# A change to a kernel

A Trainium2 kernel in raw Bass. Each change is traced through the code before it is run; then its result is given, and at the end why.

## The reference

~~~python
import jax, jax.numpy as jnp
from jax import lax
import numpy as np
D_MODEL = 2048
BATCH = 1
SEQ = 256
DEPTH = 1
D_MIX = D_MODEL
D_CONF = D_MIX // 2
D_SC = D_MIX - D_CONF
CONF_KERNEL = 31
SC_KERNEL = 3
D_IN_PROJ = 2 * D_CONF + 3 * D_SC
PEER_HEADS = 8
N_KEYS = 128
N_EXPERTS = N_KEYS * N_KEYS
D_KEY = 256
D_HALF = D_KEY // 2
TOPK_HALF = 16
TOPK = 16
TOKEN_BLOCK = 128
LN_EPS = 1e-5
DEEPNORM_ALPHA = (2.0 * DEPTH) ** 0.25
DEEPNORM_BETA = (8.0 * DEPTH) ** -0.25
kernel_name = 'hybrid_conformer_shortconv_peer_layer'
def layer_norm(x, g, b):
    xf = x.astype(jnp.float32)
    mu = jnp.mean(xf, axis=-1, keepdims=True)
    var = jnp.mean(jnp.square(xf - mu), axis=-1, keepdims=True)
    y = (xf - mu) * lax.rsqrt(var + LN_EPS) * g.astype(jnp.float32) + b.astype(jnp.float32)
    return y.astype(x.dtype)
def causal_depthwise_conv(x, w, b):
    k, c = w.shape
    y = lax.conv_general_dilated(
        x, w[:, None, :].astype(x.dtype), window_strides=(1,), padding=[(k - 1, 0)],
        dimension_numbers=('NWC', 'WIO', 'NWC'), feature_group_count=c)
    return y + b
def peer_block(x_tok, w_q, sub_keys, peer_u, peer_v):
    t = x_tok.shape[0]
    q = (x_tok @ w_q).reshape(t, PEER_HEADS, 2, D_HALF)
    s = jnp.einsum('thpc,hpnc->thpn', q, sub_keys).astype(jnp.float32)
    s1, i1 = lax.top_k(s[:, :, 0], TOPK_HALF)
    s2, i2 = lax.top_k(s[:, :, 1], TOPK_HALF)
    cand = (s1[..., :, None] + s2[..., None, :]).reshape(t, PEER_HEADS, TOPK_HALF * TOPK_HALF)
    top_s, ci = lax.top_k(cand, TOPK)
    e1 = jnp.take_along_axis(i1, ci // TOPK_HALF, axis=-1)
    e2 = jnp.take_along_axis(i2, ci % TOPK_HALF, axis=-1)
    experts = e1 * N_KEYS + e2
    g = jax.nn.softmax(top_s, axis=-1)
    u_sel = peer_u[experts]
    act = jax.nn.gelu(jnp.einsum('td,thkd->thk', x_tok, u_sel), approximate=False)
    coef = act * g.astype(act.dtype)
    v_sel = peer_v[experts]
    return jnp.einsum('thk,thkd->td', coef, v_sel)
def setup_inputs(seed: int = 0) -> dict:
    key = jax.random.key(seed)
    ks = jax.random.split(key, 20)
    f32 = jnp.float32
    L = DEPTH
    def nrm(k, shape, scale):
        return jax.random.normal(k, shape, f32) * scale
    return {
        'x': jax.random.normal(ks[0], (BATCH, SEQ, D_MODEL), f32),
        'w_in': nrm(ks[1], (L, D_MODEL, D_IN_PROJ), D_MODEL ** -0.5),
        'b_in': nrm(ks[2], (L, D_IN_PROJ), 0.02),
        'conf_conv_w': nrm(ks[3], (L, CONF_KERNEL, D_CONF), CONF_KERNEL ** -0.5),
        'conf_conv_b': nrm(ks[4], (L, D_CONF), 0.02),
        'conf_ln_g': 1.0 + nrm(ks[5], (L, D_CONF), 0.02),
        'conf_ln_b': nrm(ks[6], (L, D_CONF), 0.02),
        'sc_conv_w': nrm(ks[7], (L, SC_KERNEL, D_SC), SC_KERNEL ** -0.5),
        'sc_conv_b': nrm(ks[8], (L, D_SC), 0.02),
        'w_out': nrm(ks[9], (L, D_MIX, D_MODEL), D_MIX ** -0.5 * DEEPNORM_BETA),
        'b_out': nrm(ks[10], (L, D_MODEL), 0.02),
        'ln1_g': 1.0 + nrm(ks[11], (L, D_MODEL), 0.02),
        'ln1_b': nrm(ks[12], (L, D_MODEL), 0.02),
        'w_q': nrm(ks[13], (L, D_MODEL, PEER_HEADS * D_KEY), D_MODEL ** -0.5),
        'sub_keys': nrm(ks[14], (L, PEER_HEADS, 2, N_KEYS, D_HALF), D_HALF ** -0.5),
        'peer_u': nrm(ks[15], (L, N_EXPERTS, D_MODEL), D_MODEL ** -0.5),
        'peer_v': nrm(ks[16], (L, N_EXPERTS, D_MODEL), DEEPNORM_BETA),
        'ln2_g': 1.0 + nrm(ks[17], (L, D_MODEL), 0.02),
        'ln2_b': nrm(ks[18], (L, D_MODEL), 0.02),
    }
def reference(x, w_in, b_in, conf_conv_w, conf_conv_b, conf_ln_g, conf_ln_b,
              sc_conv_w, sc_conv_b, w_out, b_out, ln1_g, ln1_b,
              w_q, sub_keys, peer_u, peer_v, ln2_g, ln2_b):
    splits = [D_CONF, 2 * D_CONF, 2 * D_CONF + D_SC, 2 * D_CONF + 2 * D_SC]
    for l in range(DEPTH):
        h = x @ w_in[l] + b_in[l]
        a_val, a_gate, sc_b, sc_c, sc_h = jnp.split(h, splits, axis=-1)
        a = a_val * jax.nn.sigmoid(a_gate)
        a = causal_depthwise_conv(a, conf_conv_w[l], conf_conv_b[l])
        a = jax.nn.silu(layer_norm(a, conf_ln_g[l], conf_ln_b[l]))
        s = sc_b * causal_depthwise_conv(sc_c * sc_h, sc_conv_w[l], sc_conv_b[l])
        y = jnp.concatenate([a, s], axis=-1) @ w_out[l] + b_out[l]
        x = layer_norm(DEEPNORM_ALPHA * x + y, ln1_g[l], ln1_b[l])
        x_blocks = x.reshape(-1, TOKEN_BLOCK, D_MODEL)
        wq_l, sk_l, u_l, v_l = w_q[l], sub_keys[l], peer_u[l], peer_v[l]
        f = lax.map(lambda xb: peer_block(xb, wq_l, sk_l, u_l, v_l), x_blocks)
        f = f.reshape(x.shape)
        x = layer_norm(DEEPNORM_ALPHA * x + f, ln2_g[l], ln2_b[l])
    return x
_drawn_inputs = setup_inputs
def setup_inputs(seed=0):
    import zlib
    import numpy as np
    out = dict(_drawn_inputs(seed))
    spreads = {}
    factors = {'conf_ln_g': 2.901, 'conf_ln_b': 3.508, 'sc_conv_b': 2.734, 'ln2_g': 2.826, 'ln2_b': 2.842}
    for name, (base, spread) in spreads.items():
        noise = np.random.default_rng([zlib.crc32(name.encode()), seed]).standard_normal(out[name].shape)
        drawn = base * np.exp(spread * noise) if base else spread * noise
        out[name] = __import__('jax').numpy.asarray(drawn.astype(out[name].dtype))
    for name, factor in factors.items():
        out[name] = (out[name] * factor).astype(out[name].dtype)
    return out
~~~

## The kernel

This version passes the check below. Parts that the changes do not touch are left out, as marked.

~~~python
import concourse.bass as bass
from concourse import mybir
from contextlib import ExitStack
P = 128
T = 256
TB = T // P
D = 2048
KT = D // P
HALF = KT // 2
CONF_TILES = 8
SC_TILES = 8
TAPS = 31
SC_TAPS = 3
HEADS = 8
TOPK = 16
N_KEYS = 128
DCH = 512
NCH = D // DCH
GROUP = 4
GROUPS = N_KEYS // GROUP
# ... lines 21 to 27 stand in the diff
FRACTION = 0x007FFFFF
ONE = 0x3F800000
ALPHA = 2.0 ** 0.25
EPS = 1e-5
RAW = 4
# ... lines 33 to 37 left out
U_OUT = U_SC + 3 * 2 * SC_TILES
U_Q = U_OUT + NCH * HALF
U_UP = U_Q + 2 * 2 * HEADS
U_DOWN = U_UP + 2 * N_KEYS
U_END = U_DOWN + 2 * NCH * GROUPS
# ... lines 43 to 45 left out
U_ROUTED = U_UP + 40
GATE0 = 20
GATE_STEP = 3
COEF0_AT = 122
LAST = 4
G_LAST = GROUPS - LAST
U_LAST = U_DOWN + 2 * NCH * G_LAST
def gate_tile(m):
    return GATE0 + GATE_STEP * m
def gated_tokens(c):
    return BATCH * len([m for m in range(NB) if gate_tile(m) <= c])
def coef_slot(g):
    return g % 2 if g <= G_LAST else 2 + g - G_LAST - 1
def down_unit(g, j):
    if g < G_LAST:
        return U_DOWN + 2 * NCH * g + 2 * j
# ... lines 62 to 69 stand in the diff
PC_LG = PC_CB + CONF_TILES
PC_LB = PC_LG + CONF_TILES
PC_SW = PC_LB + CONF_TILES
PC_SB = PC_SW + SC_TILES * SC_TAPS
PC_END = PC_SB + SC_TILES
def build(nc, x_t, x_nat, w_in, w_out, w_q, u_w, v_w, params, sub_keys, b_out, ln1_g, ln1_b, ln2_g, ln2_b, out):
# ... lines 76 to 79 left out
    u32 = mybir.dt.uint32
# ... lines 81 to 85 left out
    with ctx:
        def sb(name, shape, dt, where=ctx):
            return where.enter_context(nc.sbuf_tensor(name, shape, dt))
        def sem(name):
            return ctx.enter_context(nc.semaphore(name))
# ... lines 91 to 93 left out
        stats = sb("stats", [P, TB, NCH, 6], f32)
        mv = sb("mv", [P, TB, 2], f32)
        rstd = sb("rstd", [P, TB, 1], f32)
        neg_mean = sb("neg_mean", [P, TB, 1], f32)
        iota_t = sb("iota_t", [P, N_KEYS, INNER], f16)
        tab1 = sb("tab1", [P, T], f16)
        tab2 = sb("tab2", [P, T], f16)
# ... lines 101 to 115 stand in the diff
        early = ExitStack()
        mix_hi = sb("mix_hi", [P, KT, T], f32r, early)
        mix_lo = sb("mix_lo", [P, KT, T], f32r, early)
# ... lines 119 to 133 left out
        iota = sb("iota", [P, P], f32, early)
        ident = sb("ident", [P, P], f32, early)
# ... lines 136 to 154 left out
        sel = sb("sel", [P, 3, TB, HEADS, TOPK], f32, route)
        ssum = sb("ssum", [P, TB, HEADS], f32, route)
        gate = sb("gate", [P, T], f32, route)
        gate_e = sb("gate_e", [P, T], u32, route)
        gate_m = sb("gate_m", [P, T], u32, route)
        gate_r = sb("gate_r", [P, T], f32, route)
        route.close()
        x1_place = ExitStack()
        sb("x1_pad", [P, 112, T], f32, x1_place)
# ... lines 164 to 173 stand in the diff
        def parts_of(u):
# ... lines 175 to 182 stand in the diff
            .rearrange("p (t w e) -> p w e t", t=BATCH, w=PARTS, e=N_KEYS)
        def gate_part(w, e0, e1):
            return gate_psum[:, w, e0:e1, :]
        def tile_pair(c):
            return hid[:, c, :]
# ... lines 188 to 190 left out
        def v_bank(j, b):
            return bank[(2 + 2 * j + b) % 8]
        USED0, GLU0, S0, TAPS0 = 1, 2, 2, 1
        raw_in = [sem(f"raw_in{i}") for i in range(RAW)]
        hi_done = sem("hi_done")
        lo_done = [sem(f"lo_done{i}") for i in range(SPLIT)]
        used = sem("used")
# ... lines 198 to 227 left out
        ln_var = sem("ln_var")
# ... lines 229 to 234 left out
        x1_out = sem("x1_out")
# ... lines 236 to 243 left out
        sel_done = sem("sel_done")
        sel_tr = sem("sel_tr")
        tabs_copied = sem("tabs_copied")
        tabs_done = sem("tabs_done")
        gelu_done = sem("gelu_done")
# ... lines 249 to 253 left out
        g_done = sem("g_done")
# ... lines 255 to 257 left out
        chi_done = sem("chi_done")
        clo_done = sem("clo_done")
        ln2_in = sem("ln2_in")
        ln2_rstd = sem("ln2_rstd")
        neg_done = sem("neg_done")
        normed = sem("normed")
        pool_ln = sem("pool_ln")
# ... lines 265 to 274 stand in the diff
            engine.wait_ge(lo_done[slot], u - slot + SPLIT)
        def vector_takes(u):
            if u < U_CONV:
                return True
            if U_Q <= u < U_ROUTED:
                return False
            return u >= U_ROUTED or u % 2 == 0
        @block.sync
        def _(sp):
            def load(slot, src, u=None):
                if u is not None:
                    wait_lo(sp, u - RAW, slot)
                sp.dma_start(raw[:, slot, :], src).then_inc(raw_in[slot], 16)
            def load_x(c):
                sp.dma_start(xt_raw[:, 4 * c:4 * c + 4, :], x_t[:, 4 * c:4 * c + 4, :]).then_inc(xt_in[c], 16)
# ... lines 290 to 297 left out
            def stream(src, base, first, end):
                with sp.Fori(first // RAW, end // RAW) as i:
                    for s in range(RAW):
                        load(s, src[RAW * i + s], base + RAW * i + s)
            stream(w_in, 0, RAW, 4 * RAW)
            sp.dma_start(acc[:, :, :], x_nat.rearrange("(b p) d -> p b d", p=P)).then_inc(xn_in, 16)
            stream(w_in, 0, 4 * RAW, 7 * RAW)
            sp.dma_start(bo[:, :], b_out.to_broadcast([P, D])).then_inc(bo_in, 16)
            stream(w_in, 0, 7 * RAW, 10 * RAW)
            sp.dma_start(keys[:, :], sub_keys).then_inc(keys_in, 16)
            stream(w_in, 0, 10 * RAW, U_OUT)
            stream(w_out, U_OUT, 0, U_Q - U_OUT)
            for dst, src in ((ln_g, ln1_g), (ln_b, ln1_b)):
                sp.dma_start(dst, src.to_broadcast([P, D])).then_inc(ln1_in, 16)
            stream(w_q, U_Q, 0, 2 * RAW)
            sp.wait_ge(x1_done, TB * NCH)
            sp.dma_start(x1_dram.rearrange("b p d -> p b d"), acc[:, :, :]).then_inc(x1_out, 16)
# ... lines 315 to 328 stand in the diff
                        u = down_unit(g, j) + h
                        load(u % RAW, v_w[2 * NCH * g + 2 * j + h], u)
            for n, (b, d) in enumerate(LN2_VECTOR):
                sp.wait_ge(fin, n + 1)
                sp.dma_start(out[b * P:(b + 1) * P, d * DCH:(d + 1) * DCH],
                             res[:, b, d * DCH:(d + 1) * DCH]).then_inc(out_done, 16)
            sp.wait_ge(out_done, 16 * NCH * TB)
        @block.gpsimd
        def _(pool):
            nc.gpsimd.iota(iota[:, :], [[1, P]], base=0, channel_multiplier=0,
                           allow_small_or_imprecise_dtypes=True).then_inc(iota_done, 1)
# ... lines 340 to 342 left out
            nc.gpsimd.memset(ident[:, :], 0.0).then_inc(pool_done, 1)
# ... lines 344 to 347 left out
            nc.gpsimd.affine_select(out=ident[:, :], in_=ident[:, :], compare_op=ALU.not_equal, fill=1.0,
                                    base=0, pattern=[[-1, P]], channel_multiplier=1).then_inc(pool_done, 1)
            def stream_rest(first, end):
                assert first % RAW == 0 and end % RAW == 0
                with pool.Fori(first // RAW, end // RAW) as i:
                    for s in range(RAW):
                        if not vector_takes(end - RAW + s):
                            pool.wait_ge(hi_done, RAW * i + s + 1)
                            nc.gpsimd.tensor_tensor(w_lo[s][:, :], raw[:, s, :], w_hi[s][:, :].bitcast(f32),
                                                    ALU.subtract).then_inc(lo_done[s], SPLIT)
            first_loop = -(-U_CONV // RAW) * RAW
            for u in range(U_CONV, first_loop):
                if not vector_takes(u):
                    pool.wait_ge(hi_done, u + 1)
                    nc.gpsimd.tensor_tensor(w_lo[u % SPLIT][:, :], raw[:, u % RAW, :],
# ... lines 363 to 369 stand in the diff
                pool.wait_ge(normed, 2 * n + 2)
                nc.gpsimd.tensor_tensor(res[:, b, sl], res[:, b, sl], ln2g[:, sl], ALU.mult).then_inc(pool_ln, 1)
                pool.wait_ge(pool_ln, n + 1)
                nc.gpsimd.tensor_tensor(res[:, b, sl], res[:, b, sl], ln2b[:, sl], ALU.add).then_inc(fin_pool, 1)
        @block.scalar
        def _(act):
# ... lines 376 to 382 stand in the diff
            def x_hi(c):
                act.wait_ge(xt_in[c], 16)
                nc.scalar.activation(xt_hi[:, 4 * c:4 * c + 4, :], xt_raw[:, 4 * c:4 * c + 4, :],
                                     ACT.Copy).then_inc(xhi_done, 1)
            hi(0, 0)
# ... lines 388 to 456 left out
            def scores_out(t):
                act.wait_ge(s_ready, t + 1)
                nc.scalar.activation(s_all[:, t, :], bank[6 + t % 2][:, 0:T], ACT.Copy).then_inc(s_copied, 1)
            for t in range(2 * HEADS):
# ... lines 461 to 464 left out
                act.wait_ge(used, USED0 + u + 2)
                if t >= 2:
                    act.wait_ge(s_ready, t - 1)
                nc.scalar.activation(q_t[t % 2][:, :], bank[4 + t % 2][:, 0:T], ACT.Copy).then_inc(qt_done, 1)
                hi(u + HLEAD + 1, u + HLEAD + 1)
# ... lines 470 to 488 stand in the diff
                    act.wait_ge(g_folded, m)
                nc.scalar.activation(gtmp[:, 0:e, :], gate_part(0, 0, e), ACT.Copy).then_inc(g_copied, 1)
            def coef_hi(g):
                act.wait_ge(g_folded, NB)
                if GROUP * (g + 1) > GATE0:
                    act.wait_ge(hid_done, GROUP * (g + 1) - GATE0)
                if g == 1:
                    act.wait_ge(used, USED0 + U_DOWN)
# ... lines 497 to 505 stand in the diff
                if c == 0:
                    scores_out(2 * HEADS - 1)
                if c == EXP_AT:
                    act.wait_ge(rt_exp_in, 1)
                    nc.scalar.activation(sel[:, 2], sel[:, 2], ACT.Exp).then_inc(rt_exp, 1)
                if c == SEL_AT:
# ... lines 512 to 541 stand in the diff
                    n_normed += 1
            for n, (b, d) in enumerate(LN2_POOL):
                act.wait_ge(fin_pool, n + 1)
                act.dma_start(out[b * P:(b + 1) * P, d * DCH:(d + 1) * DCH],
                              res[:, b, d * DCH:(d + 1) * DCH]).then_inc(out_done, 16)
        @block.vector
        def _(dve):
            tt = nc.vector.tensor_tensor
            ts = nc.vector.tensor_scalar
            stt = nc.vector.scalar_tensor_tensor
            def lo(u, slot_u):
# ... lines 553 to 601 left out
            def chunk_stats(b, d, added, x_in):
                dve.wait_ge(ln_chain, added)
                return link(nc.vector.bn_stats(stats[:, b, d, :], x_in(b, d)))
            def moments(b):
                dve.wait_ge(ln_chain, chain[0])
                dve.wait_ge(ln_chain, link(nc.vector.bn_aggr(mv[:, b, :],
                                                             stats[:, b, :, :].rearrange("p c s -> p (c s)"))))
                nc.vector.tensor_scalar_add(mv[:, b, 1:2], mv[:, b, 1:2], EPS).then_inc(ln_var, 1)
            def inverse(b, count):
                dve.wait_ge(ln_std, count)
                return link(nc.vector.reciprocal(rstd[:, b, :], rstd[:, b, :]))
# ... lines 613 to 867 left out
            def onehot1(m):
                t0 = BATCH * m
# ... lines 870 to 874 left out
            def onehot2(m):
                t0 = BATCH * m
                if m:
                    dve.wait_ge(g_done, m)
                tt(oh2g[:, :, 0, :, :], all_keys, keys_of(tab2, t0), ALU.is_equal).then_inc(oh2_eq, 1)
            def gated(m):
                t0 = BATCH * m
                dve.wait_ge(oh2_eq, m + 1)
                for w in (1, 0):
                    if w == 0:
                        dve.wait_ge(oh2_done, PARTS * m + 1)
                    tt(oh2g[:, :, w, :, :], oh2g[:, :, 0, :, :], keys_of(gate_t[:, w], t0),
                       ALU.mult).then_inc(oh2_done, 1)
            def gates_in(m):
                e = gate_tile(m)
                sl = slice(BATCH * m, BATCH * (m + 1))
                dve.wait_ge(g_copied, 2 * m + 2)
                stt(hid[:, e:N_KEYS, sl], gate_part(1, e, N_KEYS), 1.0 / LOWER, hid[:, e:N_KEYS, sl],
                    ALU.mult, ALU.add).then_inc(g_added, 1)
# ... lines 894 to 912 stand in the diff
            for c in range((U_ROUTED - LEAD - U_UP) // 2, N_KEYS):
                u = U_UP + 2 * c + LEAD
                at = (c - GATE0) % GATE_STEP
                m = (c - GATE0) // GATE_STEP + 1
                if u >= U_ROUTED:
                    lo(u, u)
# ... lines 919 to 922 left out
                if c > GATE0 and m < NB and at == 2:
                    onehot2(m)
                if u + 1 >= U_ROUTED:
                    lo(u + 1, u + 1)
                if c > GATE0 and m < NB and at == 2:
# ... lines 928 to 937 stand in the diff
                if u == U_DOWN:
# ... lines 939 to 953 stand in the diff
                scale(b, d, ln2b[:, :], needs, fin, x2_in, res)
            def rstd_out():
# ... lines 956 to 986 stand in the diff
            def stationary_unit(u, slot_u, half, dst, x_ready=None):
                wait_lo(pe, u, slot_u)
                hi_w, lo_w = w_hi[slot_u % SPLIT], w_lo[slot_u % SPLIT]
                for k in range(HALF):
                    kk = HALF * half + k
                    if x_ready and k % 4 == 0:
                        pe.wait_ge(x_ready, kk // 4 + 1)
                    sl = slice(k * P, (k + 1) * P)
                    st, en = half == 0 and k == 0, half == 1 and k == HALF - 1
# ... lines 996 to 998 left out
                i.then_inc(used, 1)
# ... lines 1000 to 1017 left out
            def out_units(u0, k0, d, first, last):
                whole = not (last and d == NCH - 1)
                for n, blocks in [(n, [0, 1]) for n in range(4)] if whole else [(n, [b]) for b in (0, 1) for n in range(4)]:
                    wait_lo(pe, u0 + n, u0 + n)
                    hi_w, lo_w = w_hi[(u0 + n) % SPLIT], w_lo[(u0 + n) % SPLIT]
                    for k in range(2):
# ... lines 1024 to 1028 left out
                        st, en = first and n == 0 and k == 0, last and n == 3 and k == 1
                        w1, w2 = hi_w[:, k * DCH:(k + 1) * DCH], lo_w[:, k * DCH:(k + 1) * DCH]
                        for b in blocks:
                            a1, a2 = mix_hi[:, kk, b * P:(b + 1) * P], mix_lo[:, kk, b * P:(b + 1) * P]
                            dst = y_banks[d][b][:, :]
# ... lines 1034 to 1062 left out
            def scores(t):
# ... lines 1064 to 1066 left out
                for b in range(TB):
                    i = mm(bank[6 + t % 2][:, b * P:(b + 1) * P], q_t[t % 2][:, b * P:(b + 1) * P],
                           keys[:, N_KEYS * t:N_KEYS * (t + 1)], start=True, stop=True)
                i.then_inc(s_ready, 1)
# ... lines 1071 to 1077 stand in the diff
            for n in range(X1_HALF, TB * NCH):
                transpose_x1(n)
            pe.wait_ge(x1lo_done, 8)
            stationary_unit(U_Q + 1, U_Q + 1, 1, bank[4][:, 0:T])
            for t in range(1, 2 * HEADS):
                u = U_Q + 2 * t
# ... lines 1084 to 1088 left out
            pe.wait_ge(qt_done, 2 * HEADS - 1)
# ... lines 1090 to 1125 left out
            with pe.Fori(1, NB // 2) as i:
                gate_round(i, False)
            with pe.Fori((GATE0 + GATE_STEP * NB) // 2, N_KEYS // 2) as i:
                for r in range(2):
                    up(2 * i + r, r)
# ... lines 1131 to 1179 stand in the diff
    import concourse.bacc as _bacc
    from concourse import mybir as _mybir
    from concourse.bass_utils import run_bass_kernel_spmd as _run
# ... lines 1183 to 1191 left out
    v_w = a["peer_v"][0].reshape(N_KEYS, GROUPS, 2, 2, NCH, DCH).transpose(1, 4, 2, 0, 3, 5)
# ... lines 1193 to 1214 left out
    for name, value in laid.items():
        value = _np.ascontiguousarray(value)
        arrays[f"in_{name}_dram"] = value
        args.append(nc.dram_tensor(f"in_{name}_dram", value.shape, _mybir.dt.from_np(value.dtype),
                                   kind="ExternalInput").ap())
    args.append(nc.dram_tensor("out_dram", _OUT_SHAPE[1:], _mybir.dt.float32, kind="ExternalOutput").ap())
# ... lines 1221 to 1223 left out
~~~

## The check

Each version is built for the chip and then run in the instruction-level simulator with its race detector on. The run must end, and the outputs must be finite and agree with the reference within bounds. A version can fail by a data race, a semaphore race, a deadlock, NaN or inf, wrong values, a read of memory that it has not written, or a refusal by the build. The simulator fills memory that was never written with NaN and refuses most reads of bytes that still belong to an earlier tile.

## Change 1, to the kernel above

~~~diff
--- before.py
+++ after.py
@@ -21,7 +21,16 @@
 BATCH = 8
 INNER = 2
 OUTER = BATCH // INNER
-NB = T // BATCH
+SPARSE = 64
+TD = T - SPARSE
+NB = TD // BATCH
+HALVES = P // SPARSE
+PICKS = HEADS * TOPK // HALVES
+ROWS = 4
+PICKS_IN = 16
+PART_OF_TILE = 6
+STAGE = 12
+STORED = 4
 PARTS = 2
 LOWER = 2.0 ** 11
 EXPONENT = 0x7F800000
@@ -62,8 +71,11 @@
     return U_LAST + 2 * LAST * j + 2 * (g - G_LAST)
 X1_ORDER = [(0, 0), (0, 1), (0, 2), (1, 0), (1, 1), (0, 3), (1, 2), (1, 3)]
 X1_HALF = 5
-LN2_VECTOR = [(0, 0), (0, 1), (0, 2), (0, 3), (1, 0), (1, 1), (1, 2)]
-LN2_POOL = [(1, 3)]
+FOLD_AT = {2: 0, 6: 1}
+LN2_VECTOR = [(1, 0), (1, 1), (0, 0), (0, 1), (0, 2)]
+LN2_POOL = [(1, 2), (1, 3), (0, 3)]
+def pick_unit(k):
+    return U_DOWN + 14 + (U_LAST - U_DOWN - 16) * k // PICKS
 PC_B = 0
 PC_CW = PC_B + 2 * CONF_TILES + 3 * SC_TILES
 PC_CB = PC_CW + CONF_TILES * TAPS
@@ -101,15 +113,16 @@
         gate_p = sb("gate_p", [P, T], bf16)
         gate_t = sb("gate_t", [P, PARTS, T], f16)
         oh1 = sb("oh1", [P, OUTER, N_KEYS, INNER], bf16)
+        def coefs(name, where):
+            return [sb(f"{name}_{part}", [P, GROUP, P], f32r, where) for part in ("hi", "lo", "both")]
         down0 = ExitStack()
-        c_pairs = [[sb("c_hi0", [P, GROUP, T], f32r, down0), sb("c_lo0", [P, GROUP, T], f32r, down0)]]
+        c_sets = [coefs("c0", down0)]
         down0.close()
         gtmp = sb("gtmp", [P, N_KEYS, BATCH], f32)
         oh2g = sb("oh2g", [P, OUTER, PARTS, N_KEYS, INNER], f16)
         down1 = ExitStack()
-        for i in (1, 2):
-            c_pairs.append([sb(f"c_hi{i}", [P, GROUP, T], f32r, down1), sb(f"c_lo{i}", [P, GROUP, T], f32r, down1)])
-        res = sb("res", [P, TB, D], f32, down1)
+        c_sets += [coefs(f"c{i}", down1) for i in (1, 2)]
+        rows_late = [sb(f"rows{i}", [P, D], f32, down1) for i in (2, 3)]
         down1.close()
         xt_hi = sb("xt_hi", [P, KT, T], f32r)
         xt_lo = sb("xt_lo", [P, KT, T], f32r)
@@ -164,10 +177,10 @@
         acc = sb("acc", [P, TB, D], f32, x1_place)
         x1_place.close()
         down2 = ExitStack()
+        res = sb("res", [P, TB, D], f32, down2)
         ln2g = sb("ln2g", [P, D], f32, down2)
         ln2b = sb("ln2b", [P, D], f32, down2)
-        for i in (3, 4):
-            c_pairs.append([sb(f"c_hi{i}", [P, GROUP, T], f32r, down2), sb(f"c_lo{i}", [P, GROUP, T], f32r, down2)])
+        c_sets += [coefs(f"c{i}", down2) for i in (3, 4)]
         tail_hi = [sb(f"tail_hi{i}", [P, HALF * P], f32r, down2) for i in range(SPLIT)]
         tail_lo = [sb(f"tail_lo{i}", [P, HALF * P], f32r, down2) for i in range(SPLIT)]
         down2.close()
@@ -175,8 +188,28 @@
             if isinstance(u, int) and u >= U_END - SPLIT:
                 return tail_hi[u % SPLIT], tail_lo[u % SPLIT]
             return w_hi[u % SPLIT], w_lo[u % SPLIT]
-        hid = sb("hid", [P, N_KEYS, T], f32)
+        hid = sb("hid", [P, N_KEYS, TD], f32)
+        folds = ExitStack()
+        y_part = [[sb(f"y{i}_{part}", [P, DCH], f32r, folds) for part in ("hi", "lo")] for i in range(2)]
+        s_part = [[sb(f"s{i}_{part}", [P, DCH], f32r, folds) for part in ("hi", "lo")] for i in range(2)]
+        folds.close()
+        rows = [sb(f"rows{i}", [P, D], f32) for i in range(2)] + rows_late
+        stage = sb("stage", [P, STAGE, SPARSE], f32)
+        picked = sb("picked", [P, D], f32)
+        sp_sel = sb("sp_sel", [P, 3, PICKS], f32)
+        sp_u = sb("sp_u", [P, 3, PICKS], u32)
+        sp_f = sb("sp_f", [P, 3, PICKS], f32)
+        sp_row = sb("sp_row", [P, 1 + NCH, PICKS], f32)
+        sp_idx = sb("sp_idx", [P, 1 + NCH, PICKS], u32)
+        sp_act = sb("sp_act", [P, PICKS], f32)
+        sp_coef = sb("sp_coef", [P, PICKS], f32)
+        sp_tok = sb("sp_tok", [P, 2], f32)
+        fold_f = sp_row[:, 0:3, :].rearrange("p a k -> p (a k)")
+        fold = sb("fold", [P, 3 * SPARSE], f32r)
         x1_dram = nc.dram_tensor("x1_spill", [TB, P, D], f32, kind="Internal").ap()
+        act_dram = nc.dram_tensor("act_spill", [N_KEYS * N_KEYS * SPARSE, 1], f32, kind="Internal").ap()
+        act_tiles = act_dram.rearrange("(c p t) o -> p c (t o)", c=N_KEYS, p=P, t=SPARSE)
+        v_rows = v_w.rearrange("u p (e c) -> (u p e) c", c=DCH)
         psum = ctx.enter_context(nc.psum_tensor("psum", [P, 8, DCH], f32))
         bank = [psum[:, i, :] for i in range(8)]
         gate_psum = psum[:, 2:6, :].rearrange("p k c -> p (k c)")\
@@ -265,10 +298,25 @@
         fin = sem("fin")
         fin_pool = sem("fin_pool")
         y0_done = sem("y0_done")
-        v0_done = sem("v0_done")
+        v1_done = sem("v1_done")
+        sp_in = sem("sp_in")
+        tok_done = sem("tok_done")
+        sp_chain = sem("sp_chain")
+        idx_done = sem("idx_done")
+        stage_out = sem("stage_out")
+        act_in = [sem(f"act_in{i}") for i in range(PICKS // PICKS_IN)]
+        coef_done = sem("coef_done")
+        rows_in = [sem(f"rows_in{i}") for i in range(ROWS)]
+        picked_done = sem("picked_done")
+        fold_made = sem("fold_made")
+        split_hi = sem("split_hi")
+        split_lo = sem("split_lo")
+        folded = sem("folded")
         out_done = sem("out_done")
         block = ctx.enter_context(nc.Block())
         coef_at = {down_unit(g, 0): g + 1 for g in range(GROUPS - 1)}
+        split_at = {U_LAST + 2 * LAST * (j + 1) + 3: j for j in range(NCH - 2)}
+        split_at[U_LAST + 2 * LAST * (NCH - 1) + 5] = NCH - 2
         PER_HEAD = 2 * 11 + 2 + 12
         def wait_lo(engine, u, slot_u):
             slot = slot_u % SPLIT
@@ -315,14 +363,15 @@
             stream(w_q, U_Q, 2 * RAW, U_UP - U_Q)
             stream(u_w, U_UP, 0, U_DOWN - U_UP)
             stream(v_w, U_DOWN, 0, 2 * RAW)
+            stream(v_w, U_DOWN, 2 * RAW, 16 * RAW)
             sp.wait_ge(x1_out, 16)
-            sp.wait_ge(used, USED0 + U_DOWN)
+            sp.wait_ge(clo_done, 2 * 6)
             sp.dma_start(res[:, :, :], x1_dram.rearrange("b p d -> p b d")).then_inc(res_in, 16)
-            stream(v_w, U_DOWN, 2 * RAW, 16 * RAW)
-            sp.wait_ge(clo_done, 4)
+            stream(v_w, U_DOWN, 16 * RAW, 24 * RAW)
+            sp.wait_ge(clo_done, 2 * 11)
             for dst, src in ((ln2g, ln2_g), (ln2b, ln2_b)):
                 sp.dma_start(dst[:, :], src.to_broadcast([P, D])).then_inc(ln2_in, 16)
-            stream(v_w, U_DOWN, 16 * RAW, U_LAST - U_DOWN)
+            stream(v_w, U_DOWN, 24 * RAW, U_LAST - U_DOWN)
             for j in range(NCH):
                 for g in range(G_LAST, GROUPS):
                     for h in range(2):
@@ -363,7 +412,45 @@
                                             w_hi[u % SPLIT][:, :].bitcast(f32),
                                             ALU.subtract).then_inc(lo_done[u % SPLIT], SPLIT)
             stream_rest(first_loop, U_Q)
-            stream_rest(U_Q, U_ROUTED)
+            stream_rest(U_Q, U_UP)
+            pool.wait_ge(x1_out, 16)
+            nc.gpsimd.iota(sp_tok[:, 0:1], [[1, 1]], base=0, channel_multiplier=1,
+                           allow_small_or_imprecise_dtypes=True).then_inc(tok_done, 1)
+            nc.gpsimd.memset(fold_f, 0.0).then_inc(fold_made, 1)
+            pool.wait_ge(fold_made, 1)
+            nc.gpsimd.tensor_tensor(fold_f[:, SPARSE:2 * SPARSE], ident[:, 0:SPARSE], ident[:, SPARSE:P],
+                                    ALU.add).then_inc(fold_made, 1)
+            pool.wait_ge(fold_made, 2)
+            nc.gpsimd.tensor_copy(fold[:, :], fold_f).then_inc(fold_made, 1)
+            stream_rest(U_UP, U_ROUTED)
+            def gather_rows(k):
+                if k >= ROWS:
+                    pool.wait_ge(picked_done, k - ROWS + 1)
+                elif k >= 2:
+                    pool.wait_ge(used, USED0 + U_DOWN)
+                for j in range(NCH):
+                    nc.gpsimd.indirect_dma_start(
+                        rows[k % ROWS][:, j * DCH:(j + 1) * DCH], None, v_rows,
+                        bass.IndirectOffsetOnAxis(sp_idx[:, 1 + j, k:k + 1], 0)).then_inc(rows_in[k % ROWS], 16)
+            def gather_acts(n):
+                for k in range(PICKS_IN * n, PICKS_IN * (n + 1)):
+                    nc.gpsimd.indirect_dma_start(
+                        sp_act[:, k:k + 1], None, act_dram,
+                        bass.IndirectOffsetOnAxis(sp_idx[:, 0, k:k + 1], 0)).then_inc(act_in[n], 16)
+            pool.wait_ge(idx_done, 1)
+            pool.wait_ge(sel_tr, 1)
+            for k in range(2):
+                gather_rows(k)
+            pool.wait_ge(stage_out, 16 * (N_KEYS // STORED))
+            gather_acts(0)
+            for k in range(2, ROWS):
+                gather_rows(k)
+            for n in range(1, PICKS // PICKS_IN):
+                gather_acts(n)
+                for k in range(ROWS + 8 * (n - 1), ROWS + 8 * n):
+                    gather_rows(k)
+            for k in range(ROWS + 8 * (PICKS // PICKS_IN - 1), PICKS):
+                gather_rows(k)
             pool.wait_ge(ln2_in, 32)
             for n, (b, d) in enumerate(LN2_POOL):
                 sl = slice(d * DCH, (d + 1) * DCH)
@@ -376,7 +463,7 @@
             def hi(u, slot_u):
                 act.wait_ge(raw_in[slot_u % RAW], 16 // RAW * (u - slot_u % RAW) + 16)
                 if isinstance(u, int) and u >= U_END - SPLIT:
-                    act.wait_ge(clo_done, 16)
+                    act.wait_ge(clo_done, 2 * 26)
                 elif not isinstance(u, int) or u >= SPLIT:
                     act.wait_ge(used, USED0 + u - (SPLIT - 1))
                 nc.scalar.activation(parts_of(slot_u)[0][:, :], raw[:, slot_u % RAW, :], ACT.Copy).then_inc(hi_done, 1)
@@ -470,19 +557,32 @@
             def gelu(c):
                 n = gated_tokens(c)
                 act.wait_ge(used, USED0 + U_UP + 2 * c + 2)
-                parts = [(hid[:, c, n:T], n, T)] if n < T else []
+                if c == 0:
+                    act.wait_ge(x1_out, 16)
+                if c >= STAGE and c % STORED == 0:
+                    act.wait_ge(stage_out, 16 * ((c - STAGE) // STORED + 1))
+                parts = [(stage[:, c % STAGE, :], TD, T)]
+                if n < TD:
+                    parts.append((hid[:, c, n:TD], n, TD))
                 if n:
                     if c - 2 >= GATE0:
                         act.wait_ge(hid_done, c - 1 - GATE0)
                     parts.append((bank[6 + c % 2][:, 0:n], 0, n))
-                for k, (dst, t0, t1) in enumerate(parts):
+                for dst, t0, t1 in parts:
                     i = nc.scalar.activation(dst, bank[c % 2][:, t0:t1], ACT.Gelu)
-                    i.then_inc(gelu_done, 2 // len(parts))
+                    i.then_inc(gelu_done, PART_OF_TILE // len(parts))
+            def acts_out(c):
+                c0 = c - STORED + 1
+                act.wait_ge(gelu_done, PART_OF_TILE * (c + 1))
+                if c0:
+                    act.wait_ge(stage_out, 16 * (c0 // STORED))
+                act.dma_start(act_tiles[:, c0:c0 + STORED, :], stage[:, c0 % STAGE:c0 % STAGE + STORED, :])\
+                    .then_inc(stage_out, 16)
             def gates_out(m):
                 e = gate_tile(m)
                 act.wait_ge(g_done, m + 1)
                 if m == 0:
-                    act.wait_ge(x1_out, 16)
+                    act.wait_ge(sp_in, 32)
                 nc.scalar.activation(hid[:, e:N_KEYS, BATCH * m:BATCH * (m + 1)], gate_part(0, e, N_KEYS), ACT.Copy)\
                     .then_inc(g_copied, 1)
                 if m:
@@ -497,9 +597,13 @@
                 elif 2 <= g <= G_LAST:
                     act.wait_ge(used, USED0 + down_unit(g - 2, NCH - 1) + 2)
                 elif g > G_LAST:
-                    act.wait_ge(clo_done, 8)
-                nc.scalar.activation(c_pairs[coef_slot(g)][0][:, :, :], hid[:, GROUP * g:GROUP * (g + 1), :], ACT.Copy)\
-                    .then_inc(chi_done, 1)
+                    act.wait_ge(clo_done, 2 * 15)
+                hi_c, _, both_c = c_sets[coef_slot(g)]
+                mine = slice(GROUP * g, GROUP * (g + 1))
+                if g == 0:
+                    act.wait_ge(g_done, NB)
+                nc.scalar.activation(hi_c[:, :, :], hid[:, mine, 0:P], ACT.Copy).then_inc(chi_done, 1)
+                nc.scalar.activation(both_c[:, :, 0:TD - P], hid[:, mine, P:TD], ACT.Copy).then_inc(chi_done, 1)
             for c in range(N_KEYS):
                 u = U_UP + 2 * c
                 hi(u + HLEAD, u + HLEAD)
@@ -512,30 +616,52 @@
                     act.wait_ge(sel_tr, 1)
                     nc.scalar.activation(gate[:, :], bank[6][:, 0:T], ACT.Copy).then_inc(tabs_copied, 1)
                     nc.scalar.activation(tab2[:, :], bank[5][:, 0:T], ACT.Copy).then_inc(tabs_copied, 1)
+                    act.wait_ge(sel_done, 1)
+                    for half in range(HALVES):
+                        act.dma_start(sp_sel[half * SPARSE:(half + 1) * SPARSE, :, :],
+                                      sel[P - SPARSE:P, :, TB - 1, half * HEADS // HALVES:(half + 1) * HEADS // HALVES, :]
+                                      .rearrange("p w h k -> p w (h k)")).then_inc(sp_in, 16)
                 for m in range(NB):
                     if gate_tile(m) == c:
                         gates_out(m)
                 hi(u + HLEAD + 1, u + HLEAD + 1)
                 gelu(c)
+                if c % STORED == STORED - 1:
+                    acts_out(c)
                 if c == COEF0_AT:
                     coef_hi(0)
+            def split_high(j):
+                if j == 0:
+                    act.wait_ge(picked_done, PICKS)
+                if j >= 2:
+                    act.wait_ge(folded, j - 1)
+                if j < NCH - 1:
+                    act.wait_ge(used, USED0 + U_LAST + 2 * LAST * (j + 1))
+                else:
+                    act.wait_ge(v1_done, 1)
+                nc.scalar.activation(y_part[j % 2][0][:, :], v_bank(j, 1), ACT.Copy).then_inc(split_hi, 1)
+                nc.scalar.activation(s_part[j % 2][0][:, :], picked[:, j * DCH:(j + 1) * DCH], ACT.Copy)\
+                    .then_inc(split_hi, 1)
             for u in range(U_DOWN, U_END):
                 if u + HLEAD < U_END:
                     hi(u + HLEAD, u + HLEAD)
                 if u in coef_at:
                     coef_hi(coef_at[u])
+                if u in split_at:
+                    split_high(split_at[u])
+            split_high(NCH - 1)
             n_normed = 0
-            for b in range(TB):
-                act.wait_ge(ln_var, TB + b + 1)
+            for turn, b in enumerate((1, 0)):
+                act.wait_ge(ln_var, TB + turn + 1)
                 nc.scalar.activation(rstd[:, b, :], mv[:, b, 1:2], ACT.Sqrt).then_inc(ln_std, 1)
                 nc.scalar.activation(neg_mean[:, b, :], mv[:, b, 0:1], ACT.Copy, scale=-1.0).then_inc(neg_done, 1)
-                act.wait_ge(neg_done, b + 1)
+                act.wait_ge(neg_done, turn + 1)
                 mine = [d for block, d in LN2_POOL if block == b]
                 for d in mine:
                     nc.scalar.activation(res[:, b, d * DCH:(d + 1) * DCH], v_bank(d, b),
                                          ACT.Identity, bias=neg_mean[:, b, :]).then_inc(normed, 1)
                     n_normed += 1
-                    act.wait_ge(ln2_rstd, b + 1)
+                    act.wait_ge(ln2_rstd, turn + 1)
                     act.wait_ge(normed, n_normed)
                     nc.scalar.activation(res[:, b, d * DCH:(d + 1) * DCH], res[:, b, d * DCH:(d + 1) * DCH],
                                          ACT.Copy, scale=rstd[:, b, :]).then_inc(normed, 1)
@@ -894,19 +1020,73 @@
                 stt(gtmp[:, 0:e, :], gate_part(1, 0, e), 1.0 / LOWER, gtmp[:, 0:e, :],
                     ALU.mult, ALU.add).then_inc(g_added, 1)
                 dve.wait_ge(g_added, 2 * m + 2)
-                dve.wait_ge(gelu_done, 2 * e)
+                dve.wait_ge(gelu_done, PART_OF_TILE * e)
                 tt(hid[:, 0:e, sl], hid[:, 0:e, sl], gtmp[:, 0:e, :], ALU.mult).then_inc(g_folded, 1)
             def gate_tile_of(c):
                 n = gated_tokens(c)
-                dve.wait_ge(gelu_done, 2 * c + 2)
+                dve.wait_ge(gelu_done, PART_OF_TILE * (c + 1))
                 tt(hid[:, c, 0:n], bank[6 + c % 2][:, 0:n], hid[:, c, 0:n], ALU.mult).then_inc(hid_done, 1)
             def coef_lo(g):
-                hi_c, lo_c = c_pairs[coef_slot(g)]
-                dve.wait_ge(chi_done, g + 1)
-                if g == 0:
-                    dve.wait_ge(g_done, NB)
-                tt(lo_c[:, :, :], hid[:, GROUP * g:GROUP * (g + 1), :], hi_c[:, :, :].bitcast(f32),
+                hi_c, lo_c, both_c = c_sets[coef_slot(g)]
+                mine = slice(GROUP * g, GROUP * (g + 1))
+                dve.wait_ge(chi_done, 2 * g + 2)
+                tt(lo_c[:, :, :], hid[:, mine, 0:P], hi_c[:, :, :].bitcast(f32), ALU.subtract).then_inc(clo_done, 1)
+                tt(both_c[:, :, TD - P:P], hid[:, mine, P:TD], both_c[:, :, 0:TD - P].bitcast(f32),
                    ALU.subtract).then_inc(clo_done, 1)
+            def selections():
+                n = [0]
+                def then(i):
+                    n[0] += 1
+                    i.then_inc(sp_chain, 1)
+                dve.wait_ge(sp_in, 32)
+                dve.wait_ge(tok_done, 1)
+                dve.wait_ge(fold_made, 3)
+                then(nc.vector.tensor_copy(sp_u[:, 0, :], sp_sel[:, 1, :]))
+                then(ts(sp_tok[:, 1:2], sp_tok[:, 0:1], float(SPARSE), -float(SPARSE), ALU.is_ge, ALU.mult))
+                dve.wait_ge(sp_chain, n[0])
+                then(tt(sp_tok[:, 0:1], sp_tok[:, 0:1], sp_tok[:, 1:2], ALU.add))
+                then(nc.vector.tensor_single_scalar(sp_u[:, 1, :], sp_u[:, 0, :], 1, ALU.bitwise_and))
+                then(nc.vector.tensor_single_scalar(sp_u[:, 2, :], sp_u[:, 0, :], 2, ALU.bitwise_and))
+                dve.wait_ge(sp_chain, n[0])
+                then(nc.vector.tensor_single_scalar(sp_u[:, 0, :], sp_u[:, 0, :], N_KEYS - GROUP, ALU.bitwise_and))
+                dve.wait_ge(sp_chain, n[0])
+                then(nc.vector.tensor_copy(sp_f[:, :, :], sp_u[:, :, :]))
+                dve.wait_ge(sp_chain, n[0])
+                then(stt(sp_row[:, 1, :], sp_f[:, 0, :], float(2 * NCH * 2 * P // GROUP), sp_f[:, 1, :],
+                         ALU.mult, ALU.add))
+                then(stt(sp_row[:, 0, :], sp_sel[:, 1, :], float(P * SPARSE), sp_tok[:, 0:1].to_broadcast([P, PICKS]),
+                         ALU.mult, ALU.add))
+                dve.wait_ge(sp_chain, n[0])
+                then(stt(sp_row[:, 1, :], sp_f[:, 2, :], float(P), sp_row[:, 1, :], ALU.mult, ALU.add))
+                then(stt(sp_row[:, 0, :], sp_sel[:, 0, :], float(SPARSE), sp_row[:, 0, :], ALU.mult, ALU.add))
+                dve.wait_ge(sp_chain, n[0])
+                then(stt(sp_row[:, 1, :], sp_sel[:, 0, :], 2.0, sp_row[:, 1, :], ALU.mult, ALU.add))
+                dve.wait_ge(sp_chain, n[0])
+                for j in range(1, NCH):
+                    then(nc.vector.tensor_scalar_add(sp_row[:, 1 + j, :], sp_row[:, 1, :], float(2 * 2 * P * j)))
+                dve.wait_ge(sp_chain, n[0])
+                nc.vector.tensor_copy(sp_idx[:, :, :], sp_row[:, :, :]).then_inc(idx_done, 1)
+            def pick_coefs(n):
+                sl = slice(PICKS_IN * n, PICKS_IN * (n + 1))
+                dve.wait_ge(act_in[n], 16 * PICKS_IN)
+                tt(sp_coef[:, sl], sp_act[:, sl], sp_sel[:, 2, sl], ALU.mult).then_inc(coef_done, 1)
+            def pick(k):
+                if k % PICKS_IN == 0:
+                    pick_coefs(k // PICKS_IN)
+                dve.wait_ge(coef_done, k // PICKS_IN + 1)
+                dve.wait_ge(rows_in[k % ROWS], 16 * NCH * (k // ROWS + 1))
+                if k == 0:
+                    i = ts(picked[:, :], rows[0][:, :], sp_coef[:, 0:1], None, ALU.mult)
+                else:
+                    dve.wait_ge(picked_done, k)
+                    i = stt(picked[:, :], rows[k % ROWS][:, :], sp_coef[:, k:k + 1], picked[:, :], ALU.mult, ALU.add)
+                i.then_inc(picked_done, 1)
+            def split_low(j):
+                dve.wait_ge(split_hi, 2 * j + 2)
+                tt(y_part[j % 2][1][:, :], v_bank(j, 1), y_part[j % 2][0][:, :].bitcast(f32),
+                   ALU.subtract).then_inc(split_lo, 1)
+                tt(s_part[j % 2][1][:, :], picked[:, j * DCH:(j + 1) * DCH], s_part[j % 2][0][:, :].bitcast(f32),
+                   ALU.subtract).then_inc(split_lo, 1)
             onehot1(0)
             onehot2(0)
             gated(0)
@@ -928,10 +1108,15 @@
                     gated(m)
                 if c >= GATE0 and at == 0 and m - 1 < NB:
                     gates_in(m - 1)
+                if c == GATE0 + 4:
+                    selections()
                 if c == COEF0_AT:
                     coef_lo(0)
             def add_down(b, d):
                 return link(stt(x2_in(b, d), columns(res, b, d), ALPHA, x2_in(b, d), ALU.mult, ALU.add))
+            def add_folded(d):
+                dve.wait_ge(folded, d + 1)
+                chunk_stats(1, d, add_down(1, d), x2_in)
             for u in range(U_DOWN, U_END):
                 if u + LEAD < U_END:
                     lo(u + LEAD, u + LEAD)
@@ -939,15 +1124,21 @@
                     gate_tile_of(N_KEYS - 1)
                 if u in coef_at:
                     coef_lo(coef_at[u])
+                for k in range(PICKS):
+                    if pick_unit(k) == u:
+                        pick(k)
+                if u in split_at and u < U_END - 2 * LAST:
+                    split_low(split_at[u])
                 j, n = (u - U_LAST) // (2 * LAST), (u - U_LAST) % (2 * LAST)
-                if u >= U_LAST and j >= 1 and n < 2 * TB:
+                if u >= U_LAST and 1 <= j < NCH - 1 and n < 2:
+                    dve.wait_ge(used, USED0 + U_LAST + 2 * LAST * j)
                     if n == 0:
-                        dve.wait_ge(used, USED0 + u)
                         dve.wait_ge(res_in, 16)
-                    if n < TB:
-                        added = add_down(n, j - 1)
+                        added = add_down(0, j - 1)
                     else:
-                        chunk_stats(n - TB, j - 1, chain[0], x2_in)
+                        chunk_stats(0, j - 1, chain[0], x2_in)
+                if u >= U_LAST and j == 2 and n == 5:
+                    add_folded(0)
             def centre2(b, d):
                 return centre(b, d, ln2g[:, :], x2_in)
             def scale2(b, d, needs):
@@ -956,31 +1147,31 @@
                 dve.wait_ge(ln_chain, chain[0])
                 nc.vector.memset(stats[:, 0, 0, 0:1], 0.0).then_inc(ln2_rstd, 1)
             d = NCH - 1
-            dve.wait_ge(v0_done, 1)
+            add_folded(1)
+            split_low(2)
+            chunk_stats(0, 2, add_down(0, 2), x2_in)
+            split_low(3)
+            add_folded(2)
+            add_folded(3)
+            moments(1)
+            dve.wait_ge(ln2_in, 32)
+            c10 = centre2(1, 0)
+            inverse(1, TB + 1)
+            rstd_out()
+            c11 = centre2(1, 1)
+            scale2(1, 0, c10 + 1)
+            scale2(1, 1, c11)
+            dve.wait_ge(used, USED0 + U_END)
             chunk_stats(0, d, add_down(0, d), x2_in)
             moments(0)
-            dve.wait_ge(ln2_in, 32)
             c00 = centre2(0, 0)
-            inverse(0, TB + 1)
+            inverse(0, TB + 2)
             rstd_out()
             c01 = centre2(0, 1)
             scale2(0, 0, c00 + 1)
             c02 = centre2(0, 2)
             scale2(0, 1, c01)
-            c03 = centre2(0, 3)
             scale2(0, 2, c02)
-            scale2(0, 3, c03)
-            dve.wait_ge(used, USED0 + U_END)
-            chunk_stats(1, d, add_down(1, d), x2_in)
-            moments(1)
-            c10 = centre2(1, 0)
-            inverse(1, TB + 2)
-            rstd_out()
-            c11 = centre2(1, 1)
-            scale2(1, 0, c10 + 1)
-            c12 = centre2(1, 2)
-            scale2(1, 1, c11)
-            scale2(1, 2, c12)
         @block.tensor
         def _(pe):
             mm = nc.tensor.matmul
@@ -1071,7 +1262,7 @@
             def up_half(c, h, c_ring):
                 u = U_UP + 2 * c + h
                 if h == 0 and not (isinstance(c, int) and c < 2):
-                    pe.wait_ge(gelu_done, 2 * c - 2)
+                    pe.wait_ge(gelu_done, PART_OF_TILE * (c - 1))
                 stationary_unit(u, U_UP + 2 * c_ring + h, h, bank[c_ring % 2][:, 0:T])
             pe.wait_ge(x1lo_done, X1_HALF)
             stationary_unit(U_Q, U_Q, 0, bank[4][:, 0:T])
@@ -1131,49 +1322,67 @@
             def down(u, ur, j, h, pair, blocks, first=False, last=False):
                 wait_lo(pe, u, ur)
                 hi_w, lo_w = parts_of(ur)
+                hi_c, lo_c, both_c = pair
                 for e in range(2):
                     w1, w2 = hi_w[:, e * DCH:(e + 1) * DCH], lo_w[:, e * DCH:(e + 1) * DCH]
-                    for b in blocks:
-                        a1 = pair[0][:, 2 * h + e, b * P:(b + 1) * P]
-                        a2 = pair[1][:, 2 * h + e, b * P:(b + 1) * P]
-                        mm(v_bank(j, b), a1, w1, start=first and h == 0 and e == 0, stop=False)
-                        mm(v_bank(j, b), a1, w2, start=False, stop=False)
-                        i = mm(v_bank(j, b), a2, w1, start=False, stop=last and h == 1 and e == 1)
+                    st, en = first and h == 0 and e == 0, last and h == 1 and e == 1
+                    n = 2 * h + e
+                    if 0 in blocks:
+                        mm(v_bank(j, 0), hi_c[:, n, :], w1, start=st, stop=False)
+                        mm(v_bank(j, 0), hi_c[:, n, :], w2, start=False, stop=False)
+                        i = mm(v_bank(j, 0), lo_c[:, n, :], w1, start=False, stop=en)
+                    if 1 in blocks:
+                        mm(v_bank(j, 1), both_c[:, n, :], w1, start=st, stop=False)
+                        i = mm(v_bank(j, 1), both_c[:, n, :], w2, start=False, stop=en)
                 return i
             def group(g, slot, first=False):
-                pe.wait_ge(clo_done, g + 1)
+                pe.wait_ge(clo_done, 2 * g + 2)
                 for j in range(NCH):
                     if first and j == 0:
                         pe.wait_ge(g_added, 2 * NB)
                     if first and j == 2:
                         pe.wait_ge(hid_done, N_KEYS - GATE0)
                     if first and j == 3:
-                        pe.wait_ge(gelu_done, 2 * N_KEYS)
+                        pe.wait_ge(gelu_done, PART_OF_TILE * N_KEYS)
                     for h in range(2):
                         n = 2 * j + h
-                        down(U_DOWN + 2 * NCH * g + n, U_DOWN + n, j, h, c_pairs[slot], [0, 1], first)\
+                        down(U_DOWN + 2 * NCH * g + n, U_DOWN + n, j, h, c_sets[slot], [0, 1], first)\
                             .then_inc(used, 1)
             group(0, 0, True)
             with pe.Fori(0, (G_LAST - 2) // 2) as p:
                 for b in range(2):
                     group(2 * p + 1 + b, 1 - b)
             group(G_LAST - 1, 1)
+            def fold_chunk(j):
+                pe.wait_ge(split_lo, 2 * j + 2)
+                dense, sparse = fold[:, SPARSE:3 * SPARSE], fold[:, 0:2 * SPARSE]
+                mm(v_bank(j, 1), dense, y_part[j % 2][0][:, :], start=True, stop=False)
+                mm(v_bank(j, 1), dense, y_part[j % 2][1][:, :], start=False, stop=False)
+                mm(v_bank(j, 1), sparse, s_part[j % 2][0][:, :], start=False, stop=False)
+                mm(v_bank(j, 1), sparse, s_part[j % 2][1][:, :], start=False, stop=True).then_inc(folded, 1)
+            pe.wait_ge(fold_made, 3)
             for j in range(NCH - 1):
                 for g in range(G_LAST, GROUPS):
                     if j == 0:
-                        pe.wait_ge(clo_done, g + 1)
+                        pe.wait_ge(clo_done, 2 * g + 2)
                     for h in range(2):
                         u = down_unit(g, j) + h
-                        down(u, u, j, h, c_pairs[coef_slot(g)], [0, 1], False, g == GROUPS - 1).then_inc(used, 1)
-            for b in range(TB):
+                        down(u, u, j, h, c_sets[coef_slot(g)], [0, 1], False, g == GROUPS - 1).then_inc(used, 1)
+                        if j == NCH - 2 and 2 * (g - G_LAST) + h in FOLD_AT:
+                            fold_chunk(FOLD_AT[2 * (g - G_LAST) + h])
+            for b in (1, 0):
                 for g in range(G_LAST, GROUPS):
                     for h in range(2):
                         u = down_unit(g, NCH - 1) + h
-                        i = down(u, u, NCH - 1, h, c_pairs[coef_slot(g)], [b], False, g == GROUPS - 1)
-                        if b:
+                        i = down(u, u, NCH - 1, h, c_sets[coef_slot(g)], [b], False, g == GROUPS - 1)
+                        if not b:
                             i.then_inc(used, 1)
-                if b == 0:
-                    i.then_inc(v0_done, 1)
+                            if (g, h) == (G_LAST + 1, 1):
+                                fold_chunk(2)
+                            if (g, h) == (G_LAST + 3, 0):
+                                fold_chunk(3)
+                if b:
+                    i.then_inc(v1_done, 1)
 _OUT_SHAPE = (1, T, D)
 def kernel(**inputs):
     import numpy as _np
~~~

### Trace

1. Hunks in order.
 - Constants: SPARSE=64, TD=192, NB=24, PICKS=64, ROWS=4, STAGE=12, STORED=4.
 - LN2 lists reordered (block 1 first); `pick_unit` added.
 - Buffers: coefficients become hi/lo/both `[P,4,128]`; `res` moves to `down2`; `hid` shrinks to 192 columns; `folds`, `rows`, `stage`, `picked`, `sp_*`, `fold`, `act_dram` and `v_rows` are new.
 - Semaphores: `v0_done` becomes `v1_done`; new ones for the sparse path.
 - SP: later `res` and `ln2` loads.
 - Pool: `fold` matrix, gathers.
 - ACT: `stage` gelu, spill, `split_high`, last norm in order (1, 0).
 - DVE: `selections`, `pick`, `split_low`, tail reordered.
 - PE: `both_c` products, `fold_chunk`, last pass block 1 first.

2. Does memory reuse in `hid` still hold? A tile is 768 bytes. `res` ends at 16384, in tile 21, group 5, so 6 groups: `wait_ge(clo_done, 2 * 6)`. The `ln2` pair ends at 32768, tile 42, group 10: `2 * 11`. c3/c4 end at 45056, tile 58, group 14: `2 * 15`. The tails, with four pairs, end at 77824, tile 101, group 25: `2 * 26`. The four thresholds match.

3. Space: `hid` 96 KiB, rows0/1 16, `stage` 3, `picked` 8, the small ones about 6, so about 129 KiB against 128 before. `down1` is 28 KiB against 32. The cursor total cannot be formed from the printed lines; growth is about 1 KiB.

4. The x1 spill at 112 to 128 KiB lies under `stage` and `sp_*`. `gelu(0)` waits for `x1_out`, and Pool waits for it before `iota`. Pool's read of `ident` is fenced by `wait_ge(fold_made, 2)`, before its subtractions for U_UP to U_UP+39. rows0/1 wait for `idx_done` and `sel_tr`; rows2/3, over `xt_hi`/`xt_lo`, wait for `used` at U_DOWN. These reuses close.

5. Gelu counts: two parts give 3+3, three give 2+2+2, and from c=89 n=192 gives two again, so always 6. `stage` at c=12 waits for 16, the DMA of tiles 0..3; at c=124 it waits for 16*29. `acts_out` waits for each previous DMA, so no partial count can be mixed up.

6. Indices. The layout `(GROUPS, NCH, 2, N_KEYS, 2, DCH)` gives row 2048g+512j+256h+2p+e. The code forms (e2&124)*512 + (e2&1) + (e2&2)*128 + 2*e1 + 512j, which agrees. The act index e2*8192+e1*64+t is at most 1048575, below 2^24, exact in the Vector engine's fp32. `sp_tok` becomes p mod 64. Each in-place step waits on `sp_chain`.

7. Gathers: row k waits for `picked_done` k-3; pick k waits for 64*(k//4+1), the full count of all four DMAs of that turn. Act batches wait for 256. Pool's order is rows 0,1, acts 0, rows 2,3, acts 1, rows 4..11, and on to 63 without a hole. pick(63) is at U_DOWN+218, before U_LAST=U_DOWN+224. No cycle appears.

8. Folding: `dense` puts y[p]+y[p+64] on outputs 0..63 and zeros above; `sparse` does the reverse. Hence the restart with `start=True` of bank 3, 5, 7, 1 is complete. It waits for `split_lo` 2j+2, behind both reads. `y_part` turn 2 waits for `folded` 1, turn 3 for 2. `y_part` lies over rows0 and `s_part` over rows1, and their first writes wait for `picked_done` 64.

9. Could the tail deadlock? Fold 0 follows unit U_LAST+18 and its split is at U_LAST+11; fold 1 follows unit 22, split at 19. In the last phase PE finishes block 1, raises `v1_done`, then needs `split_lo` 6 and 8. DVE runs `split_low(2)` and `split_low(3)` before `add_folded(2)`. ACT's `split_high(3)` needs only `folded` 2 and `v1_done`. It proceeds.

10. Coefficient slot 0 now has ACT writing over `oh2g` bytes; `if g == 0: act.wait_ge(g_done, NB)` covers it. Two chi and two clo increments per group match 2g+2 everywhere.

11. Layer norm tail, block order reversed. Does anything assume block 0 first? `rstd_out` contains `nc.vector.memset(stats[:, 0, 0, 0:1], 0.0).then_inc(ln2_rstd, 1)`, a store used only to raise a semaphore. It hits block 0, chunk 0, element 0. In the old order `moments(0)` had already consumed `stats[:, 0]` before the first `rstd_out()`.

12. New order: `chunk_stats(0, 0)` is written in the loop at j=1. After the loop come `add_folded(3)`, `moments(1)`, `inverse(1, TB + 1)`, then `rstd_out()`, which zeroes that element. Only later comes `chunk_stats(0, d, ...)` with d=3, then `moments(0)`, whose `bn_aggr` reads all 24 values of `stats[:, 0]`. Nothing rewrites chunk 0 in between. The order on DVE is fixed by `ln_chain`, so there is no race, only a zeroed field in every row of block 0.

13. Size: the Trainium skill does not say what field 0 of a `bn_stats` record is. If it is the count of one half chunk, 256 of 2048 samples drop out: the mean moves by about 0.008 sigma and the variance by about 1 percent. If it is a mean, the shift is similar. All 128 rows of block 0 would be off by some tenths of a percent to one percent, far above the precision that the hi/lo splitting aims at. The bound itself is not printed, and a field ignored by `bn_aggr` would hide it.

14. Weighing: the sparse path, reuse and waits hold on the printed lines. The one certain fault is the `stats` element cleared before `moments(0)`, on every schedule. It is finite and silent. The forecast is wrong values in tokens 0..127, with doubt resting on the tolerance and the field's meaning.

Verdict before the run: it gives wrong values (chance of passing: 27 in 100).

### Result

The version produced NaN or inf.

~~~text
NonfiniteError: mv has 128 nan elements, 100%
~~~

## Trying a fix

Steps 11 and 12 found it: `rstd_out` clears `stats[:, 0, 0, 0:1]` before `moments(0)`. The 128 NaN elements fit one `mv[:, 0, 1:2]` column, likely a zero count divided by itself in `bn_aggr`. The memset must hit a record already consumed; block 1's serves both calls.

~~~diff
--- before.py
+++ after.py
@@ -1146,5 +1146,5 @@
             def rstd_out():
                 dve.wait_ge(ln_chain, chain[0])
-                nc.vector.memset(stats[:, 0, 0, 0:1], 0.0).then_inc(ln2_rstd, 1)
+                nc.vector.memset(stats[:, 1, 0, 0:1], 0.0).then_inc(ln2_rstd, 1)
             d = NCH - 1
             add_folded(1)
~~~

Both calls of `rstd_out` now follow `moments(1)`, which waits for its own `bn_aggr` through `ln_chain`, and nothing reads `stats[:, 1]` afterwards. Block 0 keeps its four records whole. No count or space changes. The risk left is a second fault that the early NaN hid: the last norm of block 0, or values of the sparse path. Those read sound on the printed lines, so passing is likely. Chance of passing: 82 in 100.

The patched version passed the check.

The run confirms that the store into block 0's record caused the NaN; that field 0 is a count stays unproven. The patched version was not run on a chip. The patch cures the fault and gives up neither an overlap nor a part of the change. A `rstd_out` that takes the block just consumed, called with 1 and then 0, would serve as well.

## Why change 1 failed

The deciding rule comes from the code: a store used only as a signal must hit dead bytes. Before the change block 0 went first, so `moments(0)` had consumed its records before the first store, and nothing read them after the second.

A chip would also aggregate an overwritten statistic. Whether it would yield NaN there is not run.

The trace in hindsight. Steps 11 and 12 reached the cause, but step 13 drew the wrong consequence. It took a zeroed count to mean that "256 of 2048 samples drop out", assuming that the merge weights every record safely. It never tried the merge at the record in question. `stats[:, 0, 0, 0:1]` is the very first field of the 24 passed to `bn_aggr`, so under the count reading the running count is 0 as well, and a division by their sum is 0/0. That position was printed. The field's meaning was not, so NaN was the case to weigh against a small shift. Step 14 then stated without reserve that the fault "is finite and silent" and forecast wrong values; the run gave NaN.

Step 12 also says that the order "is fixed by `ln_chain`". The memset waits on `ln_chain` but increments `ln2_rstd`, for which no printed DVE line waits. That claim holds all the same for the pair of memset and `bn_aggr`: before `bn_aggr` DVE waits for `ln_chain` increments of its own instructions issued after the memset, such as `centre2(1, 1)`. The message reports no race. In the patched version the pair no longer touches the same bytes.

To carry over. When a change reorders blocks that share a dummy store used to raise a semaphore, check at every call that no later read meets the stored value: the element is already consumed, or it is written anew before its next read. If it is a statistics record, try the aggregate with that field at zero, a 0/0 in the first record included.
